# Transformer block: modulated norm, latent attention, gated convolution branch, convolutional FFN

A Trainium2 kernel in raw Bass, and a series of changes to it. Each change is traced through the code, then its result is given.

The kernel streams weight tiles through four raw slots; the scalar engine writes the high part of each into `whi`, and the vector or Pool engine writes the remainder into `wlo`, so that `mm3` can form each product from three matmuls. Attention runs as 32 trips, `g = 4h + t` for eight heads and four query tiles, on the tensor, scalar and vector queues at once, while the Pool queue runs one trip per head. In a trip the tensor engine issues `scores(g + 2)` and the transposes of the probabilities, the scalar engine takes exponentials and copies into `pthi`, and the vector engine finds maxima and writes `ptlo`. Per head, `output` multiplies the probabilities by the values, while `inverse`, `diagonals` and `row_factors` spread the reciprocal row sums into PSUM bank 6 for `output_value`. Every order between engines comes from explicit semaphore counts such as `t_ps0`, `pt_lo`, `pv_ps`, `rsum`, `diag` and `r_ps`.

## The inputs

The reference program's inputs, by name, type and shape:

~~~text
x: float32 [1, 512, 1024]
c: float32 [1, 1024]
ctx: float32 [1, 256, 1024]
c_ctx: float32 [1024]
w_ada: float32 [1, 1024, 6144]
b_ada: float32 [1, 6144]
norm1_g: float32 [1, 1024]
w_in: float32 [1, 1024, 4256]
q_norm_g: float32 [1, 384]
kv_norm_g: float32 [1, 256]
w_uq: float32 [1, 384, 768]
w_ukv: float32 [1, 256, 1024]
conv_w: float32 [1, 3, 512]
conv_b: float32 [1, 512]
w_attn_out: float32 [1, 512, 1024]
w_conv_out: float32 [1, 512, 1024]
w_o: float32 [1, 1024, 1024]
norm2_g: float32 [1, 1024]
w_up: float32 [1, 1024, 5632]
ffn_conv_w: float32 [1, 3, 5632]
ffn_conv_b: float32 [1, 5632]
w_down: float32 [1, 2816, 1024]
final_g: float32 [1024]
~~~

## The kernel

This version passes the check below. Parts that the changes do not touch are left out, as marked.

~~~python
from contextlib import ExitStack
import numpy as np
import concourse.bass as bass
from concourse import mybir
F32 = mybir.dt.float32
F32R = mybir.dt.float32r
ACT = mybir.ActivationFunctionType
ALU = mybir.AluOpType
AX = mybir.AxisListType
P = 128
D = 1024
T = 512
C = 256
K = T + C
GRID_W = 64
HEADS = 8
NOPE, ROPE, VDIM = 64, 32, 64
QK = NOPE + ROPE
QR, KVR = 384, 256
CONV = 512
FF = 2816
EPS = 1e-6
THETA = 10000.0
KV_END = KVR
KR_END = KV_END + ROPE
Q_END = KR_END + QR
CX_END = Q_END + CONV
CB_END = CX_END + CONV
CC_END = CB_END + CONV
GA_END = CC_END + D
DT = D // P
QT, KVT, CT, FT = QR // P, KVR // P, CONV // P, FF // P
TT, CTT, KT = T // P, C // P, K // P
SCALE = float(QK) ** -0.5
SLOTS = 4
UNIT = 1024
BANK = 512
R_C, R_CC, R_BADA, R_N1, R_N2, R_FG = 0, 8, 16, 64, 72, 80
R_QG = 88
R_KVG = R_QG + QT
R_CB = R_KVG + KVT
R_CW = R_CB + CT
R_END0 = R_CW + 3 * CT
R_FW = P
R_FB = R_FW + 6 * FT
R_END = R_FB + 2 * FT
U_ADA = 0
U_Q = U_ADA + 2 * DT
U_KV = U_Q + QT
U_KR = U_KV + KVT
U_UQ = U_KR + 1
U_V = U_UQ + HEADS // 2
U_N = U_V + 1
U_CONV = U_N + 1
U_MERGE = U_CONV + 3 * CT
U_O = U_MERGE + 3 * DT
U_UP = U_O + DT
U_DOWN = U_UP + 2 * FT
U_ALL = U_DOWN + FT
CONV_SPLITS = (9, 13, 17, 21)
def build(nc, x, c, ctx, c_ctx, w_ada, b_ada, norm1_g, w_in, q_norm_g, kv_norm_g, w_uq, w_ukv, conv_w,
          conv_b, w_attn_out, w_conv_out, w_o, norm2_g, w_up, ffn_conv_w, ffn_conv_b, w_down, final_g,
          rope_tab, out):
    stack = ExitStack()
    with stack:
        def sem(name):
            return stack.enter_context(nc.semaphore(name))
        def sb(name, shape, dt=F32, scope=stack):
            return scope.enter_context(nc.sbuf_tensor(name, shape, dt))
        raw = sb("raw", [P, SLOTS, UNIT])
        whi = sb("whi", [P, SLOTS, UNIT], F32R)
        wlo = sb("wlo", [P, SLOTS, UNIT], F32R)
        hhi = sb("hhi", [P, DT, T], F32R)
        hlo = sb("hlo", [P, DT, T], F32R)
        work = sb("work", [P, 6, T])
        tab = sb("tab", [P, T])
        ident = sb("ident", [P, P])
        ones = sb("ones", [P, P])
        eps = sb("eps", [P, 1])
# ... lines 80 to 142 left out
        ps = stack.enter_context(nc.psum_tensor("ps", [P, 8, BANK], F32))
        def wide(bank):
            return ps[:, bank:bank + 2, :].rearrange("p b n -> p (b n)")[:, 0:K]
        raw_loaded = [sem(f"raw_loaded{s}") for s in range(SLOTS)]
        w_hi, w_lo, w_used = sem("w_hi"), sem("w_lo"), sem("w_used")
        S = {}
        def s(name):
            if name not in S:
                S[name] = sem(name)
            return S[name]
        def wait(e, semaphore, value):
            if not (isinstance(value, int) and value <= 0):
                e.wait_ge(semaphore, value)
        def col(t, at):
            return t[:, bass.ds(at, 1)] if not isinstance(at, int) else t[:, at:at + 1]
        def at1(t, i):
            if isinstance(i, int):
                return t[:, i, :]
            return t[:, bass.ds(i, 1), :].rearrange("p a n -> p (a n)")
        def rows_of(w, k0, k1, c0, n):
            cols = w[:, c0:c0 + n] if isinstance(c0, int) else w[:, bass.ds(c0, n)]
            return cols.rearrange("(k p) n -> p k n", p=P)[:, k0:k1, :]
        def load(sp, u, slot, pieces):
            wait(sp, w_lo, u - SLOTS + 1)
            if not isinstance(u, int):
                sp.sem_inc(s("load_turn"), 1)
            for dst, src in pieces:
                sp.dma_start(dst, src).then_inc(raw_loaded[slot], 16)
        def column_tile(slot, w, c0, kt=DT):
            view = raw[:, slot, 0:kt * P].rearrange("p (k n) -> p k n", n=P)
            h = kt // 2
            return [(view[:, 0:h, :], rows_of(w, 0, h, c0, P)), (view[:, h:kt, :], rows_of(w, h, kt, c0, P))]
        def merge_tile(slot, d):
            view = raw[:, slot, :].rearrange("p (k n) -> p k n", n=P)
            return [(view[:, 0:CT, :], rows_of(w_attn_out, 0, CT, d * P, P)),
                    (view[:, CT:2 * CT, :], rows_of(w_conv_out, 0, CT, d * P, P))]
        def down_tile(slot, k):
            r = w_down[k * P:(k + 1) * P, :] if isinstance(k, int) else w_down[bass.ds(k * P, P), :]
            return [(raw[:, slot, 0:512], r[:, 0:512]), (raw[:, slot, 512:1024], r[:, 512:1024])]
        def arrived(e, u, slot):
            e.wait_ge(raw_loaded[slot], 32 * ((u - slot) // SLOTS + 1) if isinstance(u, int) else (u - slot) * 8 + 32)
        def plain(t, slot, n=UNIT):
            return [t[:, slot, 0:n]]
        def headed_raw(slot, g):
            v = raw[:, slot, 0:g * QK].rearrange("p (g n) -> p g n", n=QK)
            r = v[:, :, NOPE:QK].rearrange("p g (a h j) -> p g a h j", a=2, h=2)
            return [v, r[:, :, :, 1, :], r[:, :, :, 0, :]]
        def headed(t, slot, g):
            v = t[:, slot, 0:g * P].rearrange("p (g n) -> p g n", n=P)
            r = v[:, :, QK:P].rearrange("p g (a h j) -> p g a h j", a=2, h=2)
            return [v[:, :, 0:QK], r[:, :, :, 0, :], r[:, :, :, 1, :]]
        def views(u, slot):
            if isinstance(u, int) and u == U_KR:
                return headed_raw(slot, DT), headed(whi, slot, DT), headed(wlo, slot, DT)
            if isinstance(u, int) and U_UQ <= u < U_UQ + 4:
                return headed_raw(slot, 2 * QT), headed(whi, slot, 2 * QT), headed(wlo, slot, 2 * QT)
            return plain(raw, slot), plain(whi, slot), plain(wlo, slot)
        def split_hi(act, u, slot):
            arrived(act, u, slot)
            wait(act, w_used, u - SLOTS + 1)
            rv, hv, _ = views(u, slot)
            for n, (r, h) in enumerate(zip(rv, hv)):
                ins = nc.scalar.activation(h, r, ACT.Copy)
            ins.then_inc(w_hi, 1)
        def split_lo(e, u, slot, engine=None):
            e.wait_ge(w_hi, u + 1)
            rv, hv, lv = views(u, slot)
            for r, h, l in zip(rv, hv, lv):
                ins = (engine or nc.gpsimd).tensor_tensor(out=l, in0=r, in1=h.bitcast(F32), op=ALU.subtract)
            ins.then_inc(w_lo, 1)
        def used(e, u):
            e.wait_ge(w_used, u + 1)
        def query_ready(e, h):
            if h % 2 == 0:
                e.wait_ge(s("q_ps"), h // 2 + 1)
            else:
                used(e, U_UQ + h // 2)
        def keys_ready(e, pair, part):
            if (pair, part) == (HEADS // 2 - 1, 1):
                used(e, U_N)
            else:
                e.wait_ge(s("k_ps"), 2 * pair + part + 1)
        flat = work[:].rearrange("p a n -> p (a n)")
        sqk = [flat[:, m * K:(m + 1) * K] for m in range(2)]
        def qval(h):
            return (work[:, 3, :], qtmp[:])[h % 2]
        def probs(g):
            if g % 3 < 2:
                return prob[:, g % 3, :]
            return flat[:, 2 * T:2 * T + K]
        kraw = flat[:, 2 * T + K:2 * T + 2 * K]
        def neg_max(g):
            return small[:, 14 + g % 4:15 + g % 4]
        def exp_sum(g, n=1):
            return small[:, 18 + g % 8:18 + g % 8 + n]
        inv_sum = small[:, 8:8 + TT]
        diag = work[:, 5, :]
        G = flat[:, 0:3 * P].rearrange("p (g n) -> p g n", n=P)
        def tile_of(t, slot, k, n=P):
            return t[:, slot, k * n:(k + 1) * n]
        def mm3(pe, o, l, r, start, stop):
            pe.matmul(o, l[0], r[0], start=start, stop=False)
            pe.matmul(o, l[0], r[1], start=False, stop=False)
            return pe.matmul(o, l[1], r[0], start=False, stop=stop)
        def project(pe, o, slot, hi, lo, kt=DT, k0=0, start=True, stop=True):
            for k in range(kt):
                last = mm3(pe, o, (tile_of(whi, slot, k0 + k), tile_of(wlo, slot, k0 + k)),
                           (hi[:, k, :], lo[:, k, :]), start and k == 0, stop and k == kt - 1)
            return last
        def x3_add(dve, d):
            dve.wait_ge(s("x3_sq"), d + 1)
            if d == 0:
                nc.vector.tensor_copy(work[:, 2, :], work[:, 0, :]).then_inc(s("x3_ssq"), 1)
            else:
                dve.wait_ge(s("x3_ssq"), d)
                nc.vector.tensor_tensor(out=work[:, 2, :], in0=work[:, 2, :], in1=work[:, d % 2, :], op=ALU.add).then_inc(s("x3_ssq"), 1)
        block = stack.enter_context(nc.Block())
        @block.sync
        def _(sp):
# ... lines 262 to 284 left out
            def load_ada2(n, k, g):
                wait(sp, s("ada2_used"), n - 1)
                if not isinstance(n, int):
                    sp.sem_inc(s("load_turn"), 1)
                rows = w_ada[k * P:(k + 1) * P, :] if isinstance(k, int) else w_ada[bass.ds(k * P, P), :]
                sp.dma_start(ada2[:, g % 2, :], rows[:, (2 + g) * D:(3 + g) * D]).then_inc(s(f"ada2_loaded{g % 2}"), 16)
            for j in range(CT):
                for n, end in enumerate((Q_END, CB_END, CX_END)):
                    u = U_CONV + 3 * j + n
                    load(sp, u, u % SLOTS, column_tile(u % SLOTS, w_in, end + j * P))
                    if (j, n) in ((2, 1), (3, 1)):
                        if j == 2:
                            sp.wait_ge(s("pv_ps"), 2 * HEADS)
                        for m in range(2):
                            load_ada2(2 * (j - 2) + m, 0, 2 * (j - 2) + m)
            def merge_loads(i):
                for n in range(12):
                    dd, what = n // 3, n % 3
                    d = 4 * i + dd
                    u = U_MERGE + 12 * i + n
                    slot = n % SLOTS
                    load(sp, u, slot, merge_tile(slot, d) if what == 2 else
                         column_tile(slot, w_in, (CC_END, GA_END)[what] + d * P))
                    load_ada2(4 + 12 * i + n, 1 + 3 * i + n // 4, n % 4)
# ... lines 309 to 331 left out
            sp.wait_ge(s("stored"), 32)
        @block.gpsimd
        def _(pool):
            nc.gpsimd.memset(ident[:], 0.0).then_inc(s("consts"), 1)
            nc.gpsimd.memset(ones[:], 1.0).then_inc(s("consts"), 1)
            nc.gpsimd.memset(eps[:], EPS).then_inc(s("consts"), 1)
            pool.wait_ge(s("consts"), 3)
            nc.gpsimd.affine_select(out=ident[:], in_=ident[:], compare_op=ALU.not_equal, fill=1.0, base=0,
                                    pattern=[[-1, P]], channel_multiplier=1).then_inc(s("consts"), 1)
            nc.gpsimd.memset(chl[:].bitcast(F32), 0.0).then_inc(s("chl_zero"), 1)
            pool.wait_ge(s("mods1"), 8)
            for n in range(2 * DT):
                k, (lo, hi, g, m) = n % DT, ((0, T, 0, mod), (T, K, 1, modc))[n // DT]
                wait(pool, s("h_lo"), n - 1)
                nc.gpsimd.tensor_scalar(ht[:, n % 2, lo:hi], xnT[:, k, lo:hi], gain[:, g, k:k + 1],
                                        m[:, k:k + 1], ALU.mult, ALU.add).then_inc(s("h_t"), 1)
                if n == 4:
                    pool.wait_ge(w_lo, U_Q)
                if n in (4, 8, 11, 14):
                    split_lo(pool, U_Q + (4, 8, 11, 14).index(n), (U_Q + (4, 8, 11, 14).index(n)) % SLOTS)
            for u in range(U_Q + 4, U_CONV):
                split_lo(pool, u, u % SLOTS)
            def keys_split(h):
                pool.wait_ge(s("k_raw"), h // 2 * 2 + 2)
                wait(pool, s("s_ps"), TT * (h - 1))
                src = kraw[h % 2 * NOPE:(h % 2 + 1) * NOPE, :]
                nc.gpsimd.tensor_copy(khi[0:NOPE, h % 2, :], src).then_inc(s("k_hi"), 1)
                if h % 2 == 0:
                    pool.wait_ge(s("k_hi"), h + 1)
                    nc.gpsimd.tensor_tensor(out=klo[0:NOPE, 0, :], in0=src, in1=khi[0:NOPE, 0, :].bitcast(F32),
                                            op=ALU.subtract).then_inc(s("k_lo_even"), 1)
            def diagonals(h):
                pool.wait_ge(s("rsum"), h + 1)
                wait(pool, s("r_ps"), h)
                for t in range(TT):
                    nc.gpsimd.tensor_scalar(diag[:, t * P:(t + 1) * P], ident[:], inv_sum[:, t:t + 1], None, ALU.mult).then_inc(s("diag"), 1)
            def output_lo(h):
                r = slice((h % 2) * VDIM, (h % 2 + 1) * VDIM)
                pool.wait_ge(s("o_hi"), h + 1)
                nc.gpsimd.tensor_tensor(out=qlo[r, h // 2 * 2, :], in0=work[r, 1, :], in1=qhi[r, h // 2 * 2, :].bitcast(F32),
                                        op=ALU.subtract).then_inc(s("o_lo"), 1)
            keys_split(0)
            pool.wait_ge(s("k_lo_even"), 1)
            keys_split(1)
            pool.wait_ge(s("k_hi"), 2)
            for h in range(HEADS):
                if h >= 1:
                    pool.wait_ge(s("diag"), TT * h)
                if 1 <= h < HEADS - 1:
                    keys_split(h + 1)
                    if h % 2 == 0:
                        pool.wait_ge(s("k_hi"), h + 2)
                    else:
                        pool.wait_ge(s("k_lo_even"), h // 2 + 2)
                if h >= 1:
                    output_lo(h - 1)
                    pool.wait_ge(s("o_lo"), h)
                if 3 <= h < 7:
                    split_lo(pool, U_CONV + h - 3, h - 3)
                    pool.wait_ge(w_lo, U_CONV + h - 2)
                diagonals(h)
            pool.wait_ge(s("diag"), TT * HEADS)
            output_lo(HEADS - 1)
            pool.wait_ge(s("o_lo"), HEADS)
            for u in range(U_CONV + 4, U_MERGE):
                split_lo(pool, u, u % SLOTS)
            with pool.Fori(0, (U_DOWN - U_MERGE) // 4) as i:
                for n in range(4):
                    split_lo(pool, U_MERGE + 4 * i + n, n)
            with pool.Fori(0, FT // 4) as i:
                for n in range(4):
                    split_lo(pool, U_DOWN + 4 * i + n, n)
            for k in range(FT // 4 * 4, FT):
                split_lo(pool, U_DOWN + k, k % 4)
        @block.scalar
        def _(act):
            def rows_to(g, r0, a, n):
                act.dma_start(G[r0:r0 + n, g, :], a).then_inc(s("prm_loaded" if g == 0 else "prm_ffn_loaded"), 16)
            rows_to(0, R_C, c.rearrange("a (r n) -> (a r) n", n=P), 8)
            rows_to(0, R_CC, c_ctx.rearrange("(r n) -> r n", n=P), 8)
# ... lines 412 to 435 left out
            def xT_copy(t):
                act.wait_ge(s("xT_ps"), t + 1)
                nc.scalar.activation(xnT[:, 4:8, t * P:(t + 1) * P], ps[:, 5 + 2 * (t % 2), :]
                                     .rearrange("p (k n) -> p k n", n=P), ACT.Copy).then_inc(s("xT_act"), 1)
# ... lines 440 to 483 left out
            for h in range(HEADS):
                query_ready(act, h)
                wait(act, s("q_lo"), h - 1)
                nc.scalar.activation(qval(h)[0:NOPE, :], ps[0:NOPE, 4 + h % 4, :], ACT.Copy, scale=SCALE).then_inc(s("q_nope"), 1)
                act.wait_ge(s("q_rope"), 3 * h + 3)
                act.wait_ge(s("q_nope"), h + 1)
# ... lines 490 to 503 left out
            def keys_raw(pair, part):
                lo, hi = ((0, T), (T, K))[part]
                keys_ready(act, pair, part)
                wait(act, s("k_lo_even"), pair)
                wait(act, s("k_lo_odd"), pair)
                nc.scalar.activation(kraw[:, lo:hi], ps[:, 6, 0:hi - lo], ACT.Copy).then_inc(s("k_raw"), 1)
            keys_raw(0, 0)
            keys_raw(0, 1)
            def exps(g):
                act.wait_ge(s("nmax"), g + 1)
                wait(act, s("t_ps"), g - 2)
                nc.scalar.activation(probs(g), wide(2 * (g % 2)), ACT.Exp, bias=neg_max(g), scale=1.0,
                                     accum_out=exp_sum(g)).then_inc(s("p_exp"), 1)
            def output_part(h):
                r = slice((h % 2) * VDIM, (h % 2 + 1) * VDIM)
                act.wait_ge(s("pv_ps"), 2 * h + 2)
                wait(act, s("o_sum"), h)
                nc.scalar.activation(work[r, 0, :], ps[VDIM:P, 7, :], ACT.Copy).then_inc(s("o_part"), 1)
            def output_hi(h):
                r = slice((h % 2) * VDIM, (h % 2 + 1) * VDIM)
                act.wait_ge(s("o_val"), h + 1)
                nc.scalar.activation(qhi[r, h // 2 * 2, :], work[r, 1, :], ACT.Copy).then_inc(s("o_hi"), 1)
            exps(0)
            exps(1)
            for g in range(HEADS * TT):
                h, t = g // TT, g % TT
                act.wait_ge(s("t_ps0"), g + 1)
                wait(act, s("pv_ps"), g // 2 - 1)
                nc.scalar.activation(pthi[:, 0:4, t * P:(t + 1) * P], ps[:, 4, :].rearrange("p (k n) -> p k n", n=P),
                                     ACT.Copy).then_inc(s("pt_hi"), 1)
                act.wait_ge(s("t_ps"), g + 1)
                nc.scalar.activation(pthi[:, 4:KT, t * P:(t + 1) * P], ps[:, 5, 0:K - 4 * P].rearrange("p (k n) -> p k n", n=P),
                                     ACT.Copy).then_inc(s("pt_hi"), 1)
                if g + 2 < HEADS * TT:
                    exps(g + 2)
                if t == 0 and h >= 1:
                    output_part(h - 1)
                if t == 2 and h >= 1:
                    output_hi(h - 1)
                if t >= 2 and h % 2 == 0 and h + 2 < HEADS:
                    keys_raw(h // 2 + 1, t - 2)
                if g in CONV_SPLITS:
                    n = CONV_SPLITS.index(g)
                    split_hi(act, U_CONV + n, n)
            output_part(HEADS - 1)
            output_hi(HEADS - 1)
            for j in range(CT):
                cx, y = work[:, 3 * (j % 2), :], work[:, 3 * (j % 2) + 2, :]
                used(act, U_CONV + 3 * j)
                wait(act, s("z_lo"), j - 1)
                if j == 0:
                    act.wait_ge(s("o_lo"), HEADS)
                nc.scalar.activation(cx, ps[:, 3 * (j % 2), :], ACT.Copy).then_inc(s("c_x"), 1)
                split_hi(act, U_CONV + 3 * j + 4, (3 * j + 4) % SLOTS)
                act.wait_ge(s("c_prod"), j + 1)
                nc.scalar.activation(y, work[:, 3 * (j % 2) + 1, :], ACT.Identity, bias=prm[:, R_CB + j:R_CB + j + 1],
# ... lines 560 to 642 left out
        def _(dve):
# ... lines 644 to 647 left out
            def xT_copy(t):
                dve.wait_ge(s("xT_ps"), t + 1)
                nc.vector.tensor_copy(xnT[:, 0:4, t * P:(t + 1) * P], ps[:, 4 + 2 * (t % 2), :]
                                      .rearrange("p (k n) -> p k n", n=P)).then_inc(s("xT_dve"), 1)
            for u in range(U_ADA, U_Q):
                split_lo(dve, u, u % SLOTS, nc.vector)
                if u % 2 == 1 and u // 2 < KT:
# ... lines 655 to 657 left out
                    dve.wait_ge(s("x_rinv"), t + 1)
                    nc.vector.tensor_scalar(xt[:, t, :], xt[:, t, :], small[:, 24 + t:25 + t], None, ALU.mult).then_inc(s("x_norm"), 1)
                if u % 2 == 1 and 1 <= u // 2 <= KT:
                    xT_copy(u // 2 - 1)
# ... lines 662 to 671 left out
            for g, m in ((0, mod), (1, modc)):
                nc.vector.scalar_tensor_tensor(out=gain[:, g, :], in0=m[:, DT:2 * DT], scalar=1.0, in1=prm[:, R_N1:R_N1 + DT],
                                               op0=ALU.add, op1=ALU.mult).then_inc(s("mods1"), 2)
            for n in range(2 * DT):
                k, (lo, hi, dst, src) = n % DT, ((0, T, hlo, hhi), (T, K, clo, chi))[n // DT]
# ... lines 677 to 689 left out
            for m in range(QT):
                nc.vector.scalar_tensor_tensor(out=cqraw[:, m, :], in0=cqraw[:, m, :], scalar=prm[:, R_QG + m:R_QG + m + 1],
                                               in1=work[:, 5, :], op0=ALU.mult, op1=ALU.mult).then_inc(s("cq_t"), 1)
            for m in range(QT):
                dve.wait_ge(s("cq_hi"), m + 1)
# ... lines 695 to 701 left out
            tmp = work[NOPE:QK, 5, :]
            nc.vector.tensor_tensor(out=kr[:, 0:T], in0=ps[NOPE:QK, 0, :], in1=tab[NOPE:QK, :], op=ALU.mult).then_inc(s("kr"), 1)
            nc.vector.tensor_tensor(out=tmp, in0=ps[QK:P, 0, :], in1=tab[QK:P, :], op=ALU.mult).then_inc(s("kr"), 1)
            nc.vector.tensor_copy(kr[:, T:K], ps[NOPE:QK, 1, 0:C]).then_inc(s("kr"), 1)
            dve.wait_ge(s("kr"), 3)
            nc.vector.tensor_tensor(out=kr[:, 0:T], in0=kr[:, 0:T], in1=tmp, op=ALU.add).then_inc(s("kr"), 1)
            dve.wait_ge(s("kr"), 4)
            for b in range(2):
                nc.vector.tensor_copy(khi[NOPE:QK, b, :], kr[:, 0:K]).then_inc(s("kr"), 1)
            dve.wait_ge(s("kr"), 6)
            for b in range(2):
# ... lines 713 to 715 left out
            def value_lo(kt):
                dve.wait_ge(s("v_hi"), kt + 1)
                nc.vector.tensor_tensor(out=vs[:, kt, :, VDIM:], in0=ps[:, kt % 4, :].rearrange("p (h n) -> p h n", n=VDIM),
                                        in1=vs[:, kt, :, 0:VDIM].bitcast(F32), op=ALU.subtract).then_inc(s("v_lo"), 1)
            for h in range(HEADS):
# ... lines 721 to 723 left out
                for n, (r, at) in enumerate(((r1, NOPE), (r2, QK))):
                    nc.vector.scalar_tensor_tensor(out=r, in0=ps[at:at + ROPE, 4 + h % 4, :], scalar=SCALE, in1=tab[at:at + ROPE, :],
                                                   op0=ALU.mult, op1=ALU.mult).then_inc(s("q_rope"), 1)
                dve.wait_ge(s("q_rope"), 3 * h + 2)
                wait(dve, s("q_lo"), h - 1)
                nc.vector.tensor_tensor(out=qval(h)[NOPE:QK, :], in0=r1, in1=r2, op=ALU.add).then_inc(s("q_rope"), 1)
                dve.wait_ge(s("q_hi"), h + 1)
                nc.vector.tensor_tensor(out=qlo[0:QK, h, :], in0=qval(h)[0:QK, :], in1=qhi[0:QK, h, :].bitcast(F32),
                                        op=ALU.subtract).then_inc(s("q_lo"), 1)
                if h == 1:
                    dve.wait_ge(s("k_rms"), 1)
                    nc.vector.reciprocal(sqk[0], sqk[1]).then_inc(s("k_rinv"), 1)
                    dve.wait_ge(s("k_rinv"), 1)
                    for m in range(KVT):
                        nc.vector.scalar_tensor_tensor(out=ckraw[:, m, :], in0=ckraw[:, m, :], scalar=prm[:, R_KVG + m:R_KVG + m + 1],
                                                       in1=sqk[0], op0=ALU.mult, op1=ALU.mult).then_inc(s("ck_t"), 1)
                if h == 4:
                    for m in range(KVT):
                        dve.wait_ge(s("ck_hi"), m + 1)
                        nc.vector.tensor_tensor(out=cklo[:, m, :], in0=ckraw[:, m, :], in1=ckhi[:, m, :].bitcast(F32),
                                                op=ALU.subtract).then_inc(s("ck_lo"), 1)
            for kt in range(KT):
                value_lo(kt)
            def maxima(g):
                dve.wait_ge(s("s_ps"), g + 1)
                wait(dve, s("p_exp"), g - 3)
                nc.vector.reduce_max(neg_max(g), wide(2 * (g % 2)), AX.X, negate=True).then_inc(s("nmax"), 1)
            def inverse(h):
                dve.wait_ge(s("p_exp"), TT * (h + 1))
                wait(dve, s("diag"), TT * h)
                nc.vector.reciprocal(inv_sum, exp_sum(TT * h, TT)).then_inc(s("rsum"), 1)
            def output_value(h):
                r = slice((h % 2) * VDIM, (h % 2 + 1) * VDIM)
                dve.wait_ge(s("o_part"), h + 1)
                wait(dve, s("o_lo"), h)
                nc.vector.tensor_tensor(out=work[r, 1, :], in0=ps[0:VDIM, 7, :], in1=work[r, 0, :], op=ALU.add).then_inc(s("o_sum"), 1)
                dve.wait_ge(s("o_sum"), h + 1)
                dve.wait_ge(s("r_ps"), h + 1)
                nc.vector.tensor_tensor(out=work[r, 1, :], in0=ps[r, 6, :], in1=work[r, 1, :], op=ALU.mult).then_inc(s("o_val"), 1)
            def keys_lo(h):
                dve.wait_ge(s("k_hi"), h + 1)
                nc.vector.tensor_tensor(out=klo[0:NOPE, 1, :], in0=kraw[NOPE:P, :], in1=khi[0:NOPE, 1, :].bitcast(F32),
                                        op=ALU.subtract).then_inc(s("k_lo_odd"), 1)
            maxima(0)
            keys_lo(1)
            maxima(1)
            for g in range(HEADS * TT):
                h, t = g // TT, g % TT
                if g + 2 < HEADS * TT:
                    maxima(g + 2)
                if t == 0 and h >= 2 and h % 2 == 0:
                    keys_lo(h + 1)
                if t == 2:
                    inverse(h)
                dve.wait_ge(s("pt_hi"), 2 * g + 1)
                nc.vector.tensor_tensor(out=ptlo[:, 0:4, t * P:(t + 1) * P], in0=ps[:, 4, :].rearrange("p (k n) -> p k n", n=P),
                                        in1=pthi[:, 0:4, t * P:(t + 1) * P].bitcast(F32), op=ALU.subtract).then_inc(s("pt_lo0"), 1)
                dve.wait_ge(s("pt_hi"), 2 * g + 2)
                nc.vector.tensor_tensor(out=ptlo[:, 4:KT, t * P:(t + 1) * P],
                                        in0=ps[:, 5, 0:K - 4 * P].rearrange("p (k n) -> p k n", n=P),
                                        in1=pthi[:, 4:KT, t * P:(t + 1) * P].bitcast(F32), op=ALU.subtract).then_inc(s("pt_lo"), 1)
                if t == 1 and h >= 1:
                    output_value(h - 1)
            output_value(HEADS - 1)
            def ada2_add(n, k, g):
                gg = g * D
                if isinstance(n, int):
                    dve.wait_ge(s(f"ada2_loaded{g % 2}"), 16 * (n // 2 + 1))
                else:
                    dve.wait_ge(s(f"ada2_loaded{g % 2}"), (n - g % 2) * 8 + 16)
                cv = cvec[:, k, 0:1] if isinstance(k, int) else cvec[:, bass.ds(k, 1), 0:1].rearrange("p a b -> p (a b)")
                if isinstance(k, int) and k == 0:
                    nc.vector.tensor_scalar(adacc[:, gg:gg + D], ada2[:, g % 2, :], cv, None, ALU.mult).then_inc(s("ada2_used"), 1)
                else:
                    dve.wait_ge(s("ada2_used"), n - 3)
                    nc.vector.scalar_tensor_tensor(out=adacc[:, gg:gg + D], in0=ada2[:, g % 2, :], scalar=cv,
                                                   in1=adacc[:, gg:gg + D], op0=ALU.mult, op1=ALU.add).then_inc(s("ada2_used"), 1)
            for j in range(CT):
                b = 3 * (j % 2)
                cx, prod, y = (work[:, b + n, :] for n in range(3))
                used(dve, U_CONV + 3 * j + 1)
                dve.wait_ge(s("c_x"), j + 1)
                nc.vector.tensor_tensor(out=prod, in0=ps[:, b + 1, :], in1=cx, op=ALU.mult).then_inc(s("c_prod"), 1)
                dve.wait_ge(s("c_mid"), j + 1)
                nc.vector.scalar_tensor_tensor(out=y[:, 1:T], in0=prod[:, 0:T - 1], scalar=prm[:, R_CW + j:R_CW + j + 1],
                                               in1=y[:, 1:T], op0=ALU.mult, op1=ALU.add).then_inc(s("c_tap"), 1)
                dve.wait_ge(s("c_tap"), 2 * j + 1)
                nc.vector.scalar_tensor_tensor(out=y[:, 0:T - 1], in0=prod[:, 1:T], scalar=prm[:, R_CW + 2 * CT + j:R_CW + 2 * CT + j + 1],
                                               in1=y[:, 0:T - 1], op0=ALU.mult, op1=ALU.add).then_inc(s("c_tap"), 1)
                dve.wait_ge(s("c_tap"), 2 * j + 2)
                used(dve, U_CONV + 3 * j + 2)
                nc.vector.tensor_tensor(out=cx, in0=ps[:, b + 2, :], in1=y, op=ALU.mult).then_inc(s("c_z"), 1)
                dve.wait_ge(s("z_hi"), j + 1)
                nc.vector.tensor_tensor(out=zlo[:, j, :], in0=cx, in1=zhi[:, j, :].bitcast(F32), op=ALU.subtract).then_inc(s("z_lo"), 1)
# ... lines 818 to 820 left out
            def merge_lo(i, first):
                for dd in range(4):
                    d = 4 * i + dd
                    b, w = 4 * (dd % 2), 3 * (dd % 2)
                    for n in range(2):
                        used(dve, U_MERGE + 3 * d + 2)
                        dve.wait_ge(s("g_sig"), 2 * d + n + 1)
                        nc.vector.tensor_tensor(out=work[:, w + n, :], in0=ps[:, b + 2 + n, :], in1=work[:, w + n, :],
                                                op=ALU.mult).then_inc(s("m_prod"), 1)
                    dve.wait_ge(s("m_prod"), 2 * d + 2)
                    if not (first and dd < 2):
# ... lines 832 to 849 left out
            nc.vector.scalar_tensor_tensor(out=gain[:, 2, :], in0=mod[:, 4 * DT:5 * DT], scalar=1.0, in1=prm[:, R_N2:R_N2 + DT],
                                           op0=ALU.add, op1=ALU.mult).then_inc(s("mods2"), 1)
            for d in range(DT):
                used(dve, U_O + d)
                dve.wait_ge(s("x2_in"), d + 1)
                nc.vector.scalar_tensor_tensor(out=x2T[:, d, :], in0=ps[:, d % 4, :], scalar=mod[:, 2 * DT + d:2 * DT + d + 1],
                                               in1=x2T[:, d, :], op0=ALU.mult, op1=ALU.add).then_inc(s("x2_sum"), 1)
                dve.wait_ge(s("x2_sq"), d + 1)
                if d == 0:
# ... lines 859 to 865 left out
            def h2_t(k):
                wait(dve, s("h2_lo"), k - 1)
                nc.vector.scalar_tensor_tensor(out=work[:, k % 2, :], in0=x2T[:, k, :], scalar=gain[:, 2, k:k + 1],
                                               in1=work[:, 4, :], op0=ALU.mult, op1=ALU.mult).then_inc(s("h2_t"), 1)
            h2_t(0)
            for k in range(DT):
# ... lines 872 to 876 left out
            def up(i, first):
                for jj in range(2):
                    j = 2 * i + jj
                    for n in range(2):
                        u, p = work[:, 3 * jj + n, :], ps[:, 2 * jj + n, :]
                        dve.wait_ge(s("up_mid"), 2 * j + n + 1)
                        nc.vector.scalar_tensor_tensor(out=u[:, 1:T], in0=p[:, 0:T - 1], scalar=col(prm, R_FW + n * FT + j),
                                                       in1=u[:, 1:T], op0=ALU.mult, op1=ALU.add).then_inc(s("up_gate" if n == 0 else "up_val"), 1)
                        dve.wait_ge(s("up_gate" if n == 0 else "up_val"), 2 * j + 1)
                        nc.vector.scalar_tensor_tensor(out=u[:, 0:T - 1], in0=p[:, 1:T], scalar=col(prm, R_FW + 4 * FT + n * FT + j),
                                                       in1=u[:, 0:T - 1], op0=ALU.mult, op1=ALU.add).then_inc(s("up_gate" if n == 0 else "up_val"), 1)
                    dve.wait_ge(s("up_val"), 2 * j + 2)
                    dve.wait_ge(s("up_silu"), j + 1)
                    if not (first and jj < 2):
                        dve.wait_ge(s("f_lo"), j - 1)
                    nc.vector.tensor_tensor(out=work[:, 3 * jj + 2, :], in0=work[:, 3 * jj, :], in1=work[:, 3 * jj + 1, :],
                                            op=ALU.mult).then_inc(s("f_prod"), 1)
                    dve.wait_ge(s("f_hi"), j + 1)
                    nc.vector.tensor_tensor(out=at1(flo, j), in0=work[:, 3 * jj + 2, :], in1=at1(fhi, j).bitcast(F32),
# ... lines 896 to 899 left out
            for d in range(DT):
                dve.wait_ge(s("d_ps"), d + 1)
                nc.vector.scalar_tensor_tensor(out=x2T[:, d, :], in0=ps[:, d, :], scalar=mod[:, 5 * DT + d:5 * DT + d + 1],
                                               in1=x2T[:, d, :], op0=ALU.mult, op1=ALU.add).then_inc(s("x3_sum"), 1)
                if d >= 1:
                    x3_add(dve, d - 1)
# ... lines 906 to 910 left out
            for d in (0, 1, 2, 4, 5, 6):
                dve.wait_ge(s("y_ps"), d + 1)
                nc.vector.tensor_tensor(out=yo[:, :, d * P:(d + 1) * P], in0=ps[:, d, :].rearrange("p (t n) -> p t n", n=P),
                                        in1=inv, op=ALU.mult).then_inc(s("y_dve"), 1)
        @block.tensor
        def _(pe):
            pe.wait_ge(s("consts"), 4)
            pe.wait_ge(s("prm_loaded"), 16 * 10)
            pe.transpose(ps[:, 7, 0:R_END0], G[0:R_END0, 0, :], ident[0:R_END0, 0:R_END0]).then_inc(s("prm_ps"), 1)
            pe.wait_ge(s("chl_lo"), 1)
            def unit(u):
                pe.wait_ge(w_lo, u + 1)
            for u in range(U_ADA, U_Q):
                k, half = (u - U_ADA) // 2, (u - U_ADA) % 2
# ... lines 925 to 948 left out
            n = R_END - 2 * P
            pe.transpose(ps[:, 7, 2 * P:R_END], G[0:n, 2, :], ident[0:n, 0:n]).then_inc(s("prm_ffn_ps"), 1)
            for k in range(DT):
                pe.wait_ge(s("h_lo"), k + 1)
# ... lines 953 to 988 left out
            def keys(pair, part):
                lo, hi = ((0, T), (T, K))[part]
                slot = U_N % SLOTS
                wait(pe, s("k_raw"), 2 * pair + part)
                wait(pe, s("o_val"), 2 * pair - 2)
                for k in range(KVT):
                    w = tuple(t[:, slot, k * 512 + pair * P:k * 512 + (pair + 1) * P] for t in (whi, wlo))
                    last = mm3(pe, ps[:, 6, 0:hi - lo], w, (ckhi[:, k, lo:hi], cklo[:, k, lo:hi]), k == 0, k == KVT - 1)
                last.then_inc(w_used if (pair, part) == (HEADS // 2 - 1, 1) else s("k_ps"), 1)
# ... lines 998 to 1012 left out
            def scores(g):
                h, t = g // TT, g % TT
                wait(pe, s("p_exp"), g - 1)
                if g == 0:
                    pe.wait_ge(s("q_lo"), HEADS)
                    pe.wait_ge(s("v_lo"), KT)
                pe.wait_ge(s(("k_lo_even", "k_lo_odd")[h % 2]), h // 2 + 1)
                q = tuple(x_[0:QK, h, t * P:(t + 1) * P] for x_ in (qhi, qlo))
                for bank, lo, hi in ((1, T, K), (0, 0, T)):
                    last = mm3(pe, ps[:, 2 * (g % 2) + bank, 0:hi - lo], q,
                               (khi[0:QK, h % 2, lo:hi], klo[0:QK, h % 2, lo:hi]), True, True)
                last.then_inc(s("s_ps"), 1)
            def transposes(g):
                pe.wait_ge(s("p_exp"), g + 1)
                for half, lo, hi in ((0, 0, 4), (1, 4, KT)):
                    wait(pe, s("pt_lo" if half else "pt_lo0"), g)
                    for kt in range(lo, hi):
                        last = pe.transpose(ps[:, 4 + half, (kt - lo) * P:(kt - lo + 1) * P], probs(g)[:, kt * P:(kt + 1) * P], ident[:])
                    last.then_inc(s("t_ps" if half else "t_ps0"), 1)
            def output(h, half):
                pe.wait_ge(s("pt_lo"), TT * h + 2 * half + 2)
                wait(pe, s("o_val"), h)
                q = slice(half * 2 * P, (half + 1) * 2 * P)
                for kt in range(KT):
                    for n, p_ in enumerate((pthi, ptlo)):
                        last = pe.matmul(ps[:, 7, q], vs[:, kt, h, :], p_[:, kt, q], start=kt == 0 and n == 0,
                                         stop=kt == KT - 1 and n == 1)
                last.then_inc(s("pv_ps"), 1)
            def row_factors(h):
                pe.wait_ge(s("k_raw"), min(2 * (h // 2) + 4, HEADS))
                pe.wait_ge(s("diag"), TT * (h + 1))
                pe.matmul(ps[:, 6, :], ones[:], diag, start=True, stop=True).then_inc(s("r_ps"), 1)
            scores(0)
            scores(1)
            for g in range(HEADS * TT):
                h, t = g // TT, g % TT
                if g + 2 < HEADS * TT:
                    scores(g + 2)
                transposes(g)
                if t == 0 and h >= 1:
                    output(h - 1, 1)
                    row_factors(h - 1)
                if t == 2:
                    output(h, 0)
                if t >= 2 and h % 2 == 0 and h + 2 < HEADS:
                    keys(h // 2 + 1, t - 2)
            output(HEADS - 1, 1)
            row_factors(HEADS - 1)
            for j in range(CT):
                for n in range(3):
                    u = U_CONV + 3 * j + n
                    unit(u)
                    wait(pe, s("c_z"), j - 1)
                    project(pe, ps[:, 3 * (j % 2) + n, :], u % SLOTS, hhi, hlo).then_inc(w_used, 1)
            def merge(i, first):
                for dd in range(4):
                    d, b = 4 * i + dd, 4 * (dd % 2)
                    if first and dd == 0:
                        pe.wait_ge(s("z_lo"), CT)
                        pe.wait_ge(s("o_lo"), HEADS)
                    if not (first and dd < 2):
                        pe.wait_ge(s("m_prod"), 2 * d - 2)
                    for n in range(2):
                        m = 3 * dd + n
                        pe.wait_ge(w_lo, U_MERGE + 12 * i + m + 1)
                        project(pe, ps[:, b + n, :], m % SLOTS, hhi, hlo).then_inc(w_used, 1)
                    m = 3 * dd + 2
                    slot = m % SLOTS
                    pe.wait_ge(w_lo, U_MERGE + 12 * i + m + 1)
                    for k in range(CT):
                        mm3(pe, ps[:, b + 2, :], (tile_of(whi, slot, k), tile_of(wlo, slot, k)),
# ... lines 1084 to 1088 left out
            def mod_rows(b0):
                for b in range(b0, b0 + 4):
                    pe.matmul(ps[0:1, 4 + b % 4, :], ones[:, 0:1], adacc[:, b * 512:(b + 1) * 512], start=True, stop=True).then_inc(s("rows2_ps"), 1)
            pe.wait_ge(s("m_lo"), DT)
            def residual_in(d):
                wait(pe, s("x2_in"), d - 3)
                for t in range(TT):
                    last = pe.transpose(ps[:, 4 + d % 4, t * P:(t + 1) * P], xtok[:, t, d * P:(d + 1) * P], ident[:])
                last.then_inc(s("xT2_ps"), 1)
# ... lines 1098 to 1122 left out
            def up(i):
                for jj in range(2):
                    j = 2 * i + jj
                    for n in range(2):
                        m = 2 * jj + n
                        pe.wait_ge(w_lo, U_UP + 4 * i + m + 1)
                        pe.wait_ge(s("up_gate" if n == 0 else "up_val"), 2 * j - 2)
                        project(pe, ps[:, m, :], m, hhi, hlo).then_inc(w_used, 1)
# ... lines 1131 to 1143 left out
            def down(k, slot, start=False):
                pe.wait_ge(w_lo, U_DOWN + k + 1)
                pe.wait_ge(s("f_lo"), k + 1)
                for n, m in enumerate((4, 5, 6, 7, 0, 1, 2, 3)):
                    if start and n == 4:
                        pe.wait_ge(s("up_val"), 2 * FT)
                    last = mm3(pe, ps[:, m, :], (tile_of(whi, slot, m), tile_of(wlo, slot, m)),
                               (at1(fhi, k), at1(flo, k)), start, False)
                last.then_inc(w_used, 1)
# ... lines 1153 to 1159 left out
            def result(d):
                pe.wait_ge(s("y_t"), d + 1)
                for t in range(TT):
                    last = pe.transpose(ps[:, d, t * P:(t + 1) * P], yT[:, d, t * P:(t + 1) * P], ident[:])
                last.then_inc(s("y_ps"), 1)
            pe.wait_ge(w_lo, U_ALL)
            pe.wait_ge(s("f_lo"), FT)
            for m in range(DT):
# ... lines 1168 to 1179 left out
_SHARED = ["x", "c", "ctx", "c_ctx", "w_ada", "b_ada", "norm1_g", "w_in", "q_norm_g", "kv_norm_g", "w_uq", "w_ukv",
# ... lines 1181 to 1193 left out
def kernel(**inputs):
# ... lines 1195 to 1204 left out
    for name, a in arrays.items():
        args.append(nc.dram_tensor(name, a.shape, mybir.dt.from_np(a.dtype), kind="ExternalInput").ap())
    args.append(nc.dram_tensor("out_dram", (T, D), F32, kind="ExternalOutput").ap())
# ... lines 1208 to 1211 left out
~~~

## The check

Each version is built for the chip and then run in the instruction-level simulator with its race detector on. The run must end, and the outputs must be finite and agree with the reference within bounds. A version can fail by a data race (a PSUM bank conflict among them), a semaphore race, a deadlock, NaN or inf, wrong values, a read of memory that it has not written, or a refusal by the build. The simulator fills memory that was never written with NaN and refuses most reads of bytes that still belong to an earlier tile.

## Change 1, to the kernel above

~~~diff
--- before.py
+++ after.py
@@ -355,7 +355,7 @@
                 pool.wait_ge(s("k_raw"), h // 2 * 2 + 2)
                 wait(pool, s("s_ps"), TT * (h - 1))
                 src = kraw[h % 2 * NOPE:(h % 2 + 1) * NOPE, :]
-                nc.gpsimd.tensor_copy(khi[0:NOPE, h % 2, :], src).then_inc(s("k_hi"), 1)
+                nc.gpsimd.tensor_scalar(khi[0:NOPE, h % 2, :], src, 1.0, None, ALU.mult).then_inc(s("k_hi"), 1)
                 if h % 2 == 0:
                     pool.wait_ge(s("k_hi"), h + 1)
                     nc.gpsimd.tensor_tensor(out=klo[0:NOPE, 0, :], in0=src, in1=khi[0:NOPE, 0, :].bitcast(F32),
@@ -363,8 +363,8 @@
             def diagonals(h):
                 pool.wait_ge(s("rsum"), h + 1)
                 wait(pool, s("r_ps"), h)
-                for t in range(TT):
-                    nc.gpsimd.tensor_scalar(diag[:, t * P:(t + 1) * P], ident[:], inv_sum[:, t:t + 1], None, ALU.mult).then_inc(s("diag"), 1)
+                nc.gpsimd.tensor_tensor(out=diag.rearrange("p (t n) -> p t n", n=P), in0=ident[:].unsqueeze(1).to_broadcast([P, TT, P]),
+                                        in1=inv_sum.unsqueeze(2).to_broadcast([P, TT, P]), op=ALU.mult).then_inc(s("diag"), 1)
             def output_lo(h):
                 r = slice((h % 2) * VDIM, (h % 2 + 1) * VDIM)
                 pool.wait_ge(s("o_hi"), h + 1)
@@ -375,22 +375,20 @@
             keys_split(1)
             pool.wait_ge(s("k_hi"), 2)
             for h in range(HEADS):
-                if h >= 1:
-                    pool.wait_ge(s("diag"), TT * h)
-                if 1 <= h < HEADS - 1:
-                    keys_split(h + 1)
-                    if h % 2 == 0:
-                        pool.wait_ge(s("k_hi"), h + 2)
+                diagonals(h)
+                pool.wait_ge(s("diag"), h + 1)
+                if h + 2 < HEADS:
+                    keys_split(h + 2)
+                    if h % 2 == 1:
+                        pool.wait_ge(s("k_hi"), h + 3)
                     else:
                         pool.wait_ge(s("k_lo_even"), h // 2 + 2)
                 if h >= 1:
                     output_lo(h - 1)
                     pool.wait_ge(s("o_lo"), h)
-                if 3 <= h < 7:
-                    split_lo(pool, U_CONV + h - 3, h - 3)
-                    pool.wait_ge(w_lo, U_CONV + h - 2)
-                diagonals(h)
-            pool.wait_ge(s("diag"), TT * HEADS)
+                if 2 <= h < 6:
+                    split_lo(pool, U_CONV + h - 2, h - 2)
+                    pool.wait_ge(w_lo, U_CONV + h - 1)
             output_lo(HEADS - 1)
             pool.wait_ge(s("o_lo"), HEADS)
             for u in range(U_CONV + 4, U_MERGE):
@@ -528,7 +526,6 @@
             for g in range(HEADS * TT):
                 h, t = g // TT, g % TT
                 act.wait_ge(s("t_ps0"), g + 1)
-                wait(act, s("pv_ps"), g // 2 - 1)
                 nc.scalar.activation(pthi[:, 0:4, t * P:(t + 1) * P], ps[:, 4, :].rearrange("p (k n) -> p k n", n=P),
                                      ACT.Copy).then_inc(s("pt_hi"), 1)
                 act.wait_ge(s("t_ps"), g + 1)
@@ -750,7 +747,7 @@
                 nc.vector.reduce_max(neg_max(g), wide(2 * (g % 2)), AX.X, negate=True).then_inc(s("nmax"), 1)
             def inverse(h):
                 dve.wait_ge(s("p_exp"), TT * (h + 1))
-                wait(dve, s("diag"), TT * h)
+                wait(dve, s("diag"), h)
                 nc.vector.reciprocal(inv_sum, exp_sum(TT * h, TT)).then_inc(s("rsum"), 1)
             def output_value(h):
                 r = slice((h % 2) * VDIM, (h % 2 + 1) * VDIM)
@@ -771,8 +768,6 @@
                 h, t = g // TT, g % TT
                 if g + 2 < HEADS * TT:
                     maxima(g + 2)
-                if t == 0 and h >= 2 and h % 2 == 0:
-                    keys_lo(h + 1)
                 if t == 2:
                     inverse(h)
                 dve.wait_ge(s("pt_hi"), 2 * g + 1)
@@ -782,6 +777,8 @@
                 nc.vector.tensor_tensor(out=ptlo[:, 4:KT, t * P:(t + 1) * P],
                                         in0=ps[:, 5, 0:K - 4 * P].rearrange("p (k n) -> p k n", n=P),
                                         in1=pthi[:, 4:KT, t * P:(t + 1) * P].bitcast(F32), op=ALU.subtract).then_inc(s("pt_lo"), 1)
+                if t == 0 and h >= 2 and h % 2 == 0:
+                    keys_lo(h + 1)
                 if t == 1 and h >= 1:
                     output_value(h - 1)
             output_value(HEADS - 1)
@@ -1040,7 +1037,7 @@
                 last.then_inc(s("pv_ps"), 1)
             def row_factors(h):
                 pe.wait_ge(s("k_raw"), min(2 * (h // 2) + 4, HEADS))
-                pe.wait_ge(s("diag"), TT * (h + 1))
+                pe.wait_ge(s("diag"), h + 1)
                 pe.matmul(ps[:, 6, :], ones[:], diag, start=True, stop=True).then_inc(s("r_ps"), 1)
             scores(0)
             scores(1)
@@ -1048,12 +1045,12 @@
                 h, t = g // TT, g % TT
                 if g + 2 < HEADS * TT:
                     scores(g + 2)
+                if t == 3:
+                    output(h, 0)
                 transposes(g)
                 if t == 0 and h >= 1:
                     output(h - 1, 1)
                     row_factors(h - 1)
-                if t == 2:
-                    output(h, 0)
                 if t >= 2 and h % 2 == 0 and h + 2 < HEADS:
                     keys(h // 2 + 1, t - 2)
             output(HEADS - 1, 1)
~~~

The change builds diag with one broadcast multiply per head, rescales the diag waits, reorders keys_split, keys_lo and output, replaces a copy in keys_split, and removes the scalar queue's pv_ps wait. Two things are to be checked: whether output finishes reading each block of pthi before the next head overwrites it, and whether every wait on diag, k_hi and k_lo_even can be met in the new order.

Head h owns trips 4h to 4h+3 of `g`. The first `pthi` copy of a trip waits for `t_ps0` at `g + 1`. `output(h, 0)`, reading columns 0 to 255, now stands in trip 4h+3 ahead of `transposes(g)`; `output(h, 1)`, reading the other half, follows the transposes of trip 4h+4. Head h+1 rewrites the halves from trips 4h+4 and 4h+6, each after a transpose queued behind the reader. The Trainium skill's page "TensorE: Matmul & The Clock Gate" says that matmuls complete in program order and that a transpose is one, so `t_ps0` proves the reads finished.

`diagonals` posts `diag` once per head; `inverse(h)` asks h and `row_factors(h)` asks h+1. Pool trip h needs `rsum` from vector trip 4h+2, `r_ps` from tensor trip 4h, `s_ps` from tensor trip 4h+1, and scalar counts from trip 4h+3 or earlier. Its `keys_split(h + 2)` raises `k_hi` to h+3, and for even h `k_lo_even` to h//2+2. The users come later: `row_factors(h)` and `keys_lo` in trip 4h+4, `scores` in trip 4h+6. No wait looks forward, so no circle forms.

Verdict: it passes the check.

Result: the version passed the check.

## Change 2, on top of change 1

~~~diff
--- before.py
+++ after.py
@@ -355,7 +355,7 @@
                 pool.wait_ge(s("k_raw"), h // 2 * 2 + 2)
                 wait(pool, s("s_ps"), TT * (h - 1))
                 src = kraw[h % 2 * NOPE:(h % 2 + 1) * NOPE, :]
-                nc.gpsimd.tensor_scalar(khi[0:NOPE, h % 2, :], src, 1.0, None, ALU.mult).then_inc(s("k_hi"), 1)
+                nc.gpsimd.tensor_copy(khi[0:NOPE, h % 2, :], src).then_inc(s("k_hi"), 1)
                 if h % 2 == 0:
                     pool.wait_ge(s("k_hi"), h + 1)
                     nc.gpsimd.tensor_tensor(out=klo[0:NOPE, 0, :], in0=src, in1=khi[0:NOPE, 0, :].bitcast(F32),
@@ -526,6 +526,7 @@
             for g in range(HEADS * TT):
                 h, t = g // TT, g % TT
                 act.wait_ge(s("t_ps0"), g + 1)
+                wait(act, s("pv_ps"), g // 2 - 1)
                 nc.scalar.activation(pthi[:, 0:4, t * P:(t + 1) * P], ps[:, 4, :].rearrange("p (k n) -> p k n", n=P),
                                      ACT.Copy).then_inc(s("pt_hi"), 1)
                 act.wait_ge(s("t_ps"), g + 1)
~~~

The change returns the khi write in keys_split to tensor_copy and puts a pv_ps wait before the scalar engine's first pthi copy of each step. Two things are to be checked: whether the output call that supplies each awaited pv_ps count can run without needing that pthi copy, and whether khi receives the rounded value that the klo subtraction expects.

With g = 4h+t, the new wait asks for 2h-1 when t is 0 or 1 and for 2h when t is 2 or 3; `wait` drops values of zero or less, so it begins at g = 4. The count 2h-1 comes from `output(h - 1, 0)` in tensor trip 4h-1, which needs `pt_lo` at 4h-2. The count 2h comes from `output(h - 1, 1)` in tensor trip 4h, which needs `pt_lo` at 4h, posted in vector trip 4h-1. Both need `o_val` at h-1, posted in vector trip 4h-3. None of these counts needs a copy of trip 4h or later, so the waits are met.

In `keys_split` only the instruction changes; source, destination slice and `k_hi` increment stay. The Trainium skill's "GPSIMD Engine Reference" says that ordinary elementwise work computes in fp32, where multiplying by 1.0 changes nothing, so the copy hands `khi` the same numbers in the same type. Each `klo` subtraction on rows `0:NOPE` reads the stored `khi` through `.bitcast(F32)` after a wait on `k_hi`, so the high and low parts still match.

Verdict: it passes the check.

Result: the version passed the check.

## Change 3, to the kernel above

~~~diff
--- before.py
+++ after.py
@@ -57,7 +57,7 @@
 U_UP = U_O + DT
 U_DOWN = U_UP + 2 * FT
 U_ALL = U_DOWN + FT
-CONV_SPLITS = (9, 13, 17, 21)
+CONV_SPLITS = (8, 14, 20, 26)
 def build(nc, x, c, ctx, c_ctx, w_ada, b_ada, norm1_g, w_in, q_norm_g, kv_norm_g, w_uq, w_ukv, conv_w,
           conv_b, w_attn_out, w_conv_out, w_o, norm2_g, w_up, ffn_conv_w, ffn_conv_b, w_down, final_g,
           rope_tab, out):
~~~

The change moves the four steps at which the scalar engine calls split_hi for the first convolution units to 8, 14, 20 and 26. Two things are to be checked: whether each split_lo in the head loop gets its w_hi count without holding up a diagonals call that the scalar engine's progress needs, and whether w_used and raw_loaded can reach the awaited counts by the new steps.

In the Pool loop, `split_lo(pool, U_CONV + h - 3, h - 3)` runs for h = 3 to 6, ahead of `diagonals(h)`, and needs `w_hi` from the scalar splits now in trips 8, 14, 20 and 26. Just before it, `output_lo(h - 1)` waits for `o_hi` at h, posted by `output_hi(h - 1)` in scalar trip 4h+2: trips 14, 18, 22 and 26. Three splits come in earlier trips, and in trip 26 the split stands after `output_hi(5)` with nothing of Pool's trip 6 between. `diagonals(6)` is first needed by `row_factors(6)` in tensor trip 28. The splits hold up no needed `diagonals` call.

`split_hi` for unit 28+n asks `w_used` for 25+n. Before its loop over `g` the scalar queue passes `query_ready(act, 7)`, which needs 26 and covers n = 0 and 1. In trip 19 `keys_raw(3, 1)` waits for `used(e, U_N)`, which is 28, before trips 20 and 26. The loads of units 28 to 31 wait only for `w_lo` at 25 to 28, posted by splits ahead of Pool's head loop. Both counts are reachable.

Verdict: it passes the check.

Result: the version passed the check.

## Change 4, on top of change 1

~~~diff
--- before.py
+++ after.py
@@ -526,6 +526,7 @@
             for g in range(HEADS * TT):
                 h, t = g // TT, g % TT
                 act.wait_ge(s("t_ps0"), g + 1)
+                wait(act, s("pv_ps"), g // 2 - 1)
                 nc.scalar.activation(pthi[:, 0:4, t * P:(t + 1) * P], ps[:, 4, :].rearrange("p (k n) -> p k n", n=P),
                                      ACT.Copy).then_inc(s("pt_hi"), 1)
                 act.wait_ge(s("t_ps"), g + 1)
~~~

The change puts a wait for pv_ps at g // 2 - 1 before the scalar engine's first pthi copy of each step. Two things are to be checked: whether the output call that raises pv_ps to that count precedes, in the tensor queue, everything that depends on this copy, and whether that count covers the last read of the pthi columns being overwritten.

With g = 4h+t, the awaited value is 2h-1 for t = 0 and 1, and 2h for t = 2 and 3; values of zero or less are dropped, so trips 0 to 3 do not wait. `output(h - 1, 0)` supplies 2h-1 in tensor trip 4h-1, and `output(h - 1, 1)` supplies 2h in trip 4h. Their `pt_lo` needs are 4h-2 and 4h, met by copies made before trip 4h. On the tensor queue the first dependant of copy g is `transposes(g + 1)`, which waits for `pt_lo0` at g+1. The suppliers stand one, two, two and three trips ahead of trip g for t = 0, 1, 2, 3, so none sits behind a dependant.

The copy of trip 4h+t writes columns t * P to (t+1) * P. In head h-1, the tensor engine reads columns 0 to 255 only in `output(h - 1, 0)` and columns 256 to 511 only in `output(h - 1, 1)`, each after the `pt_lo` count that ends the vector engine's reads of that half. Each posts `pv_ps` on its last matmul, over `pthi` and `ptlo` and all KT = 6 key tiles. The awaited count is exactly the one raised by the last reader of the half being overwritten.

Verdict: it passes the check.

Result: the version passed the check.

## Change 5, on top of change 4

~~~diff
--- before.py
+++ after.py
@@ -748,7 +748,7 @@
                 nc.vector.reduce_max(neg_max(g), wide(2 * (g % 2)), AX.X, negate=True).then_inc(s("nmax"), 1)
             def inverse(h):
                 dve.wait_ge(s("p_exp"), TT * (h + 1))
-                wait(dve, s("diag"), h)
+                wait(dve, s("diag"), TT * h)
                 nc.vector.reciprocal(inv_sum, exp_sum(TT * h, TT)).then_inc(s("rsum"), 1)
             def output_value(h):
                 r = slice((h % 2) * VDIM, (h % 2 + 1) * VDIM)
~~~

The change makes inverse wait for diag at TT * h instead of h before it writes inv_sum. Two things are to be checked: whether the diag increments issued by diagonals for the earlier heads add up to the count that inverse awaits, and whether diagonals can issue those increments without the rsum increment that follows this wait.

In the version it starts from, `diagonals(h)` is a single broadcast `nc.gpsimd.tensor_tensor` carrying `.then_inc(s("diag"), 1)`. After heads 0 to h-1 the count is therefore h, and after all eight heads it is 8. The changed wait asks for TT * h: nothing for h = 0, since `wait` skips zero, then 4 for h = 1, 8 for h = 2, and 28 for h = 7. When `inverse(1)` is reached in vector trip g = 6, `diagonals(0)` has posted 1, so three increments are missing.

Those three can come only from later `diagonals` calls. `diagonals(1)` opens with `pool.wait_ge(s("rsum"), h + 1)`, which is `rsum` at 2. `inverse(0)` has posted 1, and the second increment sits on the reciprocal of `inverse(1)`, directly behind the new wait. So the vector engine holds that reciprocal until `diag` reaches 4, while Pool holds `diagonals(1)` until the reciprocal has posted `rsum`. Both queues are in order, and every other instruction still to add to either count stands behind one of these two waits. The two engines wait for each other and the kernel deadlocks at head 1.

Verdict: it deadlocks.

Result: the version deadlocked.

~~~text
DeadlockException: Deadlock detected!
simulate(): machine quiescent with 20 timeline(s) still parked — deadlock:
  Core 0: PL waits for DVE, DVE waits for PL.
  The program has branches, so an instruction said to be still to come may never run.
  Core 0: PL is stuck at I-764 (EventSemaphore, just before kernel.py:366): rsum (Sem125) is 1 and must be >= 2. DVE I-2369 (Reciprocal, kernel.py:752) would add 1, but DVE is stuck at it; 6 more instructions 
~~~

## Change 6, to the kernel above

~~~diff
--- before.py
+++ after.py
@@ -750,7 +750,7 @@
                 nc.vector.reduce_max(neg_max(g), wide(2 * (g % 2)), AX.X, negate=True).then_inc(s("nmax"), 1)
             def inverse(h):
                 dve.wait_ge(s("p_exp"), TT * (h + 1))
-                wait(dve, s("diag"), TT * h)
+                wait(dve, s("diag"), h)
                 nc.vector.reciprocal(inv_sum, exp_sum(TT * h, TT)).then_inc(s("rsum"), 1)
             def output_value(h):
                 r = slice((h % 2) * VDIM, (h % 2 + 1) * VDIM)
~~~

The change makes inverse wait for diag at h instead of TT * h before it writes inv_sum, while diagonals still increments diag TT times per head. Two things are to be checked: whether all reads of inv_sum by diagonals(h - 1) are ordered before the reciprocal in inverse(h), and whether diagonals(h) reads inv_sum only after that reciprocal and before the next one.

`diagonals(h - 1)` issues TT = 4 multiplies, each reading one column of `inv_sum`, and leaves `diag` at 4h. The changed wait admits `inverse(h)` at h, which for h = 1 is one multiply of the four. The vector queue passes another gate first. In trip 4h+1 `output_value(h - 1)` waits for `r_ps` at h, and `inverse(h)` stands in trip 4h+2. That `r_ps` count is posted by the matmul of `row_factors(h - 1)`, issued after `pe.wait_ge(s("diag"), TT * (h + 1))`, which for head h-1 is 4h. All four reads are therefore complete before the reciprocal starts, and the weaker wait is met on arrival.

`diagonals(h)` starts with `pool.wait_ge(s("rsum"), h + 1)`, and the reciprocal of `inverse(h)` posts exactly that count, so the reads see the values of head h. The next writer is `inverse(h + 1)` in vector trip 4h+6. Trip 4h+5 has by then waited in `output_value(h)` for `r_ps` at h+1, which stands behind `diag` at 4h+4. The four reads lie between the two reciprocals.

Verdict: it passes the check.

Result: the version passed the check.
